# A change to a kernel

A Trainium2 kernel in raw Bass. Each change is traced through the code before it is run; then its result is given, and at the end why.

## The inputs

From the reference program:

~~~python
D_MODEL = 1024
BATCH = 1
SEQ = 256
DEPTH = 2
N_MIXERS = 3
CHUNK = 128
Q_BLOCK = 128
NORM_EPS = 1e-6
MEM_TOKENS = 256
MEM_HEADS = 4
MEM_HEAD_DIM = 128
MEM_WIDTH = MEM_HEADS * MEM_HEAD_DIM
GM_GROUPS = 8
GM_GROUP_DIM = 128
GM_WIDTH = GM_GROUPS * GM_GROUP_DIM
MLA_HEADS = 8
MLA_NOPE = 128
MLA_ROPE = 64
MLA_V = 128
MLA_Q_LORA = 768
MLA_KV_LORA = 256
ROPE_THETA = 10000.0
ML_HEADS = 4
ML_DV = 256
ML_DK = 128
CONV_K = 4
FF_DENSE = 2816
N_EXPERTS = 8
TOP_K = 2
FF_EXPERT = 1792
kernel_name = 'hybrid_gmlp_mla_mlstm_memory_moe_trunk'
~~~

The reference program's inputs, by name, type and shape:

~~~text
x: float32 [1, 256, 1024]
mem: float32 [1, 256, 1024]
positions: int32 [1, 256]
attn_norm: float32 [2, 1024]
mem_norm: float32 [2, 1024]
w_mem_kv: float32 [2, 1024, 1024]
ffn_norm: float32 [2, 1024]
final_norm: float32 [1024]
gm_w_in: float32 [1, 1024, 2560]
gm_v_norm: float32 [1, 1024]
gm_w_s: float32 [1, 8, 128, 128]
gm_b_s: float32 [1, 8, 128]
gm_w_out: float32 [1, 1536, 1024]
mla_w_in: float32 [1, 1024, 1600]
mla_q_norm: float32 [1, 768]
mla_w_uq: float32 [1, 768, 1536]
mla_kv_norm: float32 [1, 256]
mla_w_ukv: float32 [1, 256, 2048]
mla_w_out: float32 [1, 1536, 1024]
ml_w_in: float32 [0, 1024, 3592]
ml_conv_w: float32 [0, 4, 1024]
ml_conv_b: float32 [0, 1024]
ml_gate_b: float32 [0, 8]
ml_h_norm: float32 [0, 1024]
ml_w_out: float32 [0, 1536, 1024]
ff_w_gate: float32 [1, 1024, 2816]
ff_w_up: float32 [1, 1024, 2816]
ff_w_down: float32 [1, 2816, 1024]
moe_w_router: float32 [1, 1024, 8]
moe_b_router: float32 [1, 8]
moe_w_gate: float32 [1, 8, 1024, 1792]
moe_w_up: float32 [1, 8, 1024, 1792]
moe_w_down: float32 [1, 8, 1792, 1024]
~~~

## The kernel

This version passes the check below. Parts that the changes do not touch are left out, as marked.

~~~python
import numpy as np
import concourse.bass as bass
from concourse import mybir
from contextlib import ExitStack
F32 = mybir.dt.float32
F32R = mybir.dt.float32r
I32 = mybir.dt.int32
ALU = mybir.AluOpType
ACT = mybir.ActivationFunctionType
AX = mybir.AxisListType
P = 128
D = 1024
SEQ = 256
NT = SEQ // P
# ... lines 15 to 18 left out
NG = GM // P
# ... lines 20 to 27 left out
E = 8
FE = 1792
EB = FE // P
ECH = FE // 2
EN = ECH // 2
EPS = 1e-6
# ... lines 34 to 38 left out
CAT = KD + MH
# ... lines 40 to 49 left out
    for _ in range(3):
# ... lines 51 to 55 left out
def build(nc, x, mem, positions, attn_norm, mem_norm, w_mem_kv, ffn_norm, final_norm,
# ... lines 57 to 60 left out
    def rows(w, k0, k, c0, n):
        return w[k0 * P:(k0 + k) * P, c0:c0 + n].rearrange("(k p) n -> p k n", p=P)
    units = []
    def add(w, k0, k, c0, n):
# ... lines 65 to 92 left out
    for h0, n_heads, c0, c1 in ((0, HEADS, NOPE, QK), (0, 4, 0, NOPE), (4, 4, 0, NOPE)):
# ... lines 94 to 98 left out
    U_MOE = len(units)
# ... lines 100 to 113 left out
    def n_pieces(u, it=0):
# ... lines 115 to 121 left out
    A_OF = numbered(("q0", 2), ("gv0", 1), ("k0", 2), ("v0", 1), ("gv1", 1), ("gu", 2), ("mix", 2),
# ... lines 123 to 131 left out
    A_FF = [A_OF["ff0"], A_OF["ff1"]]
# ... lines 133 to 135 left out
    A_RT = A_OF["router"]
# ... lines 137 to 139 left out
                    ("att1 last", 1), ("lat", 12), ("fn1", 4), ("experts", 0))
    T_X = [T_OF["x0"], T_OF["x1"]]
    T_MEM = [T_OF["mem0"], T_OF["mem1"]]
    T_WS, T_U = T_OF["ws"], T_OF["u"]
    T_FN = [T_OF["fn0"], T_OF["fn1"]]
    T_FH = [T_OF["fh0"], T_OF["fh1"]]
    T_C, T_ROPE = T_OF["c"], T_OF["rope"]
# ... lines 147 to 153 stand in the diff
    N_MEM, N_X, N_FN, N_CQ, N_CKV, N_FINAL = (0, 3), (1, 4), (2, 7), 5, 6, 8
    MEM_GROUPS = [(t, (2 * i, 2 * i + 1), SEQ) for t in range(NT) for i in range(2)]
    LAT_GROUPS = [(t, hs, n) for i in (0, 4)
                  for t, hs, n in ((0, tuple(range(i, i + 4)), P),
                                   (1, (i, i + 1), SEQ), (1, (i + 2, i + 3), SEQ))]
    class Heads:
        def __init__(self, groups, s0, t0, last_out, cat0, values):
# ... lines 161 to 167 left out
    with ctx:
        def sb(name, shape, dt=F32):
            return ctx.enter_context(nc.sbuf_tensor(name, shape, dt))
        def sem(name):
            return ctx.enter_context(nc.semaphore(name))
# ... lines 173 to 175 left out
        xT = [sb(f"xT_{s}", [P, CAT * SEQ], F32R) for s in ("hi", "lo")]
        wk = [sb(f"wk_{s}", [P, 3072], F32R) for s in ("hi", "lo")]
        sel = sb("sel", [P, NT * P], F32R)
        selT = sb("selT", [P, NT * P], F32R)
        h = sb("h", [P, NT, D])
        R1 = sb("R1", [P, 2048])
        R2 = sb("R2", [P, 2048])
        R3 = sb("R3", [P, 4096])
        GB1 = sb("GB1", [P, D])
        GB2 = sb("GB2", [P, D])
# ... lines 186 to 189 left out
        ones = sb("ones", [P, P])
# ... lines 191 to 198 left out
        ssum = sb("ssum", [P, 9, 2])
        rstd = sb("rstd", [P, 9, 2])
        vss = sb("vss", [P, NT, NG])
        vrs = sb("vrs", [P, NT, NG])
        mhalf = sb("mhalf", [P, NT * NG])
# ... lines 204 to 212 left out
        top = sb("top", [P, NT, 8])
        which = sb("which", [P, NT, 8], mybir.dt.uint32)
        half_sum = sb("half_sum", [P, NT, 2])
        ahead = sb("ahead", [P, NT, E])
        rt = sb("rt", [P, 12, NT, E])
        r1 = sb("r1", [P, 10, NT])
        rsm = sb("rsm", [P, NT * 32])
        nround = sb("nround", [P, 1], I32)
        slot_of = sb("slot_of", [P, NT, E])
# ... lines 222 to 228 left out
        A = [[ctx.enter_context(nc.psum_tensor(f"A{p}{t}", [P, 512], F32)) for t in range(2)]
             for p in range(2)]
        T = [ctx.enter_context(nc.psum_tensor(f"T{b}", [P, 512], F32)) for b in range(2)]
        S = [ctx.enter_context(nc.psum_tensor(f"S{b}", [P, 512], F32)) for b in range(2)]
# ... lines 233 to 238 left out
        t_done, s_done = sem("t_done"), sem("s_done")
        mixed_done, route_mm, scat_done = sem("mixed_done"), sem("route_mm"), sem("scat_done")
        a_free = [sem(f"a_free{i}") for i in range(2)]
        t_free = [sem(f"t_free{i}") for i in range(2)]
        s_free = [sem(f"s_free{i}") for i in range(2)]
# ... lines 244 to 250 left out
        rstd_done = sem("rstd_done")
        pool_step = sem("pool_step")
        xn_done = sem("xn_done")
        vss_done, vrs_done, vn_done = sem("vss_done"), sem("vrs_done"), sem("vn_done")
        max_done = sem("max_done")
        exp_done = sem("exp_done")
        prob_done = sem("prob_done")
# ... lines 258 to 270 stand in the diff
        xs_hi, xs_done = sem("xs_hi"), sem("xs_done")
        act_step = sem("act_step")
        dve_step = sem("dve_step")
        out_done = sem("out_done")
        block = ctx.enter_context(nc.Block())
        xTv = [a[:, :].rearrange("p (k s) -> p k s", s=SEQ) for a in xT]
        wkv = [a[:, 0:FB * SEQ].rearrange("p (k s) -> p k s", s=SEQ) for a in wk]
        xg = [a[:, 0:KD * P] for a in xT]
        hT = [a[:, KD * P:KD * P + EB * P] for a in xT]
        xs = [a[:, 0:NT * D].rearrange("p (t d) -> p t d", t=NT) for a in wk]
        ys = [a[:, NT * D:NT * D + D] for a in wk]
        xrow, yrow = R1[:, 0:D], R1[:, D:2 * D]
        xn = R1[:, :].rearrange("p (t d) -> p t d", t=NT)
        gu = xn
        lat = xn
# ... lines 286 to 290 left out
        mk = R3[:, 0:1024].rearrange("p (h s) -> p h s", h=MH)
        mv = R3[:, 1024:2048].rearrange("p (t n) -> p t n", t=NT)
        mq = R3[:, 2048:3072].rearrange("p (h s) -> p h s", h=MH)
        wsT = R3[:, 3072:4096].rearrange("p (g s) -> p g s", g=NG)
        kn = R3[:, 0:2048].rearrange("p (h s) -> p h s", h=HEADS)
        lv = R3[:, 2048:4096].rearrange("p (t n) -> p t n", t=NT)
        fhid = R3[:, 0:NT * FHALF].rearrange("p (t n) -> p t n", t=NT)
        esilu = R3[:, 0:ECH]
        ehid = R3[:, ECH:2 * ECH]
        wsr = R3[:, 0:1024].rearrange("p (g s) -> p g s", g=NG)
# ... lines 301 to 306 stand in the diff
        qr = GB1[:, :].rearrange("p (t h r) -> p t h r", t=NT, h=HEADS)
        qrT = GB2[:, :].rearrange("p (i s) -> p i s", i=4)
        tmp = R3[:, 3072:4096].rearrange("p (i t h r) -> p i t h r", i=4, t=NT, h=4)
        junk, junk_v, junk_end = R3[:, 3072:4096], R3[:, 2048:3072], R1[:, D:2 * D]
        mem_heads = [Heads(MEM_GROUPS, S_MEM[i], T_OF[f"att{i}"], last, KD, mv)
                     for i, last in enumerate((T_OF["att0"] + 7, T_OF["att1 last"]))]
        lat_heads = Heads(LAT_GROUPS, S_LAT, T_OF["lat"], T_OF["lat"] + 11, 0, lv)
# ... lines 314 to 320 left out
        def _(sp):
            def load(u, src):
# ... lines 323 to 327 left out
                if u in (U_QR, *U_UQ):
                    dst = dst.rearrange("p (k h c) -> p k h c", k=k, h=src.shape[2])
                    for kk in range(k):
                        done = raw_full if kk == k - 1 else blocks_in
                        sp.dma_start(dst[:, kk], src[:, kk]).then_inc(done[u % RAW], 16)
                else:
                    sp.dma_start(dst.rearrange("p (k n) -> p k n", n=n), src
                                 ).then_inc(raw_full[u % RAW], 16)
            sp.dma_start(GB2[0:1, :], attn_norm[0:1, :]).then_inc(gb2_first, 16)
            for half in range(2):
                cols = slice(half * 512, (half + 1) * 512)
                sp.dma_start(h[:, :, cols], x[0][:, cols].rearrange("(t p) d -> p t d", p=P)
# ... lines 340 to 354 left out
            def expert_loads(e, ve):
                for j in range(MU):
                    u = U_MOE + j
                    at, half = (u % RAW) * UNIT, UNIT // 2
                    for i in range(2):
                        sp.wait_ge(lo_done, n_pieces(u - RAW, ve) + FINE // 2 * (i + 1))
                        dst = raw[:, at + i * half:at + (i + 1) * half]
                        if j < 8:
                            w = (moe_w_gate, moe_w_up)[j // 2 % 2]
                            k0, c0 = 4 * (j % 2) + 2 * i, ECH * (j // 4)
                            src = w[0, bass.ds(e, 1), k0 * P:(k0 + 2) * P, c0:c0 + ECH]
# ... lines 366 to 368 left out
                        else:
                            c, c0 = (j - 8) // 2, (2 * (j % 2) + i) * half
                            src = moe_w_down[0, bass.ds(e, 1), c * ECH:(c + 1) * ECH, :]
                            sp.dma_start(dst, src.rearrange("e (p k) n -> p (e k n)", p=P)[:, c0:c0 + half]
                                         ).then_inc(half_full[u % RAW][i], 16)
                    if j == 5:
                        for b in range(2):
                            sp.wait_ge(s_free[b], ve + S_MOE // 2 + 1)
                        sp.dma_start(slots[bass.ds(ve, 1)].rearrange("b p d -> p (b d)"), yrow
                                     ).then_inc(y_stored, 16)
                    if j == 9:
                        sp.wait_ge(xg_in, 16 * 2 * NT)
                        sp.wait_ge(t_done, ve * PER_T + T_MOE + 2)
# ... lines 382 to 385 left out
            sp.wait_ge(route_done, 1)
# ... lines 387 to 390 left out
            for t in range(NT):
                sp.wait_ge(xn_done, XN_OF["final"] + t + 1)
                sp.dma_start(out[0, t * P:(t + 1) * P, :], xn[:, t]).then_inc(out_done, 16)
            sp.wait_ge(out_done, 16 * NT)
        @block.tensor
        def _(pe):
# ... lines 397 to 400 left out
            def t_job(j):
                if j >= 2:
                    pe.wait_ge(t_free[j % 2], 2 * (j // 2))
                return T[j % 2]
            def s_job(j):
                if j >= 2:
                    pe.wait_ge(s_free[j % 2], j // 2)
                return S[j % 2]
# ... lines 409 to 442 left out
            def heads_T(u, j, acts, late=(), between=None):
                bank = a_job(j)[0]
# ... lines 445 to 450 left out
            def transposes(j, blocks):
                bank = t_job(j)
                for i, b in enumerate(blocks):
                    last = nc.tensor.transpose(bank[:, i * P:(i + 1) * P], b, ident[:, :])
                last.then_inc(t_done, 1)
# ... lines 456 to 463 left out
            def attend(a, g, scores):
                if g + 1 < a.n:
                    t, hs, n = a.groups[g + 1]
                    bank = s_job(a.s0 + g + 1)
# ... lines 468 to 473 left out
                if g >= 1:
                    t, hs, n = a.groups[g - 1]
                    transposed(a.t_prob(g - 1))
                    bank = t_job(a.t_out(g - 1))
# ... lines 478 to 485 left out
                    last.then_inc(t_done, 1)
# ... lines 487 to 574 left out
            for hf in range(2):
                gu_units, down_units = U_FF[hf]
                j0, tj = A_FF[hf], T_FH[hf]
# ... lines 578 to 691 left out
            def logits(t, half):
                transposed(T_FN[1] + 2 * t + half)
                if t == 0 and half == 0:
                    a_job(A_RT)
                    pe.wait_ge(router_set, 1)
                for kk in range(4 * half, 4 * half + 4):
                    last = nc.tensor.matmul(A[A_RT % 2][t][:, 0:E], xnT[:, kk, t * P:(t + 1) * P], wr[:, kk, :],
# ... lines 699 to 704 stand in the diff
                      (1, 0, 2): lambda: (transposed(att.t_out(5)), turn_h(0, 1)),
                      (1, 1, 2): lambda: turn_h(1, 0),
                      (1, 1, 3): lambda: (logits(0, 0), logits(0, 1))}
            for t in range(NT):
                for c in range(2):
                    u = U_OUT[1][2][c]
                    for kk in range(4):
                        if (t, c, kk) in beside:
                            beside[t, c, kk]()
                        if t == 0:
                            split_ready(u, kk)
                        last = three(pair[c][t][:, :], [a[:, 4 + kk, t * P:(t + 1) * P] for a in xTv],
# ... lines 717 to 746 stand in the diff
                    j = tj + b
                    pe.wait_ge(t_free[j % 2], ve * PER_T + 2 * (j // 2))
                    for i in range(4):
# ... lines 750 to 760 stand in the diff
            last.then_inc(sel_turned, 1)
            def scatter(t):
                for c in range(2):
                    s = S_MOE + 2 + 2 * t + c
                    pe.wait_ge(s_free[s % 2], rounds * (PER_S // 2) + s // 2)
                    for n in range(2):
                        last = nc.tensor.matmul(S[s % 2][:, :], selT[:, t * P:(t + 1) * P],
# ... lines 768 to 770 left out
            def hidden_expert(ve, units4, j, before_second):
                pe.wait_ge(a_free[j % 2], ve * 4 + 2 * (j // 2))
                for n, u in enumerate(units4):
                    if n:
                        before_second()
                    for kk in range(4):
# ... lines 777 to 779 left out
                        for b in range(2):
                            mov = (part(hi, u, kk, b * EN, EN), part(lo, u, kk, b * EN, EN))
                            last = three(A[j % 2][b][:, 0:EN], stat, mov, k == 0, k == 7)
                    last.then_inc(used, 1)
            def hidden_T_expert(ve, c, tj):
                j = A_MOE + 2 * c + 1
                pe.wait_ge(a_free[j % 2], ve * 4 + 2 * (j // 2 + 1))
                for n, nb_ in enumerate((4, 3)):
                    j = tj + n
# ... lines 789 to 793 left out
                    last.then_inc(t_done, 1)
            def down(ve, i):
                u, c, second = U_MOE + 8 + i, i // 2, i % 2
                if i == 0:
                    for s in (S_MOE + 2, S_MOE + 3):
                        pe.wait_ge(s_free[s % 2], ve * (PER_S // 2) + s // 2)
# ... lines 800 to 810 left out
            pe.wait_ge(route_done, 1)
            rounds = pe.value_load(nround[0:1, 0:1], min_val=E, max_val=2 * E)
            t1 = T_MOE + 2
            with pe.Fori(0, rounds) as ve:
                U = U_MOE
                def gathered(b):
                    pe.wait_ge(t_free[(T_MOE + b) % 2], ve * PER_T + 2 * ((T_MOE + b) // 2 + 1))
# ... lines 818 to 840 left out
        def _(act):
            def act_copy(out, in_):
                return nc.scalar.activation(out, in_, ACT.Copy)
            def split(u, it=0, ids=None):
                n = len(bounds(u)) - 1
                if u < U_MOE:
                    act.wait_ge(raw_full[u % RAW], 16 * (u // RAW + 1))
                if u in (U_QR, *U_UQ):
                    act.wait_ge(blocks_in[u % RAW], 16 * (QL // P - 1))
                if u >= SPLIT:
                    act.wait_ge(used, it * MU + u - SPLIT + 1)
                for i in range(n) if ids is None else ids:
                    if u >= U_MOE and i % (n // 2) == 0:
                        act.wait_ge(half_full[u % RAW][i // (n // 2)],
                                    it * (16 * MU // RAW) + 16 * ((u - U_MOE) // RAW + 1))
                    act_copy(piece(hi, SPLIT, u, i), piece(raw, RAW, u, i)).then_inc(hi_done, 1)
            def square_sums(n, src, n_cols=D, c0=0, scratch=junk):
                for t in range(NT):
                    if n or t:
                        act.wait_ge(ssum_done, 2 * n + t)
                    nc.scalar.activation(scratch[:, 0:n_cols], src[:, t, c0:c0 + n_cols], ACT.Square,
                                         accum_out=ssum[:, n, t:t + 1]).then_inc(ssum_done, 1)
            def t_bank(j, n=4):
                act.wait_ge(t_done, j + 1)
                return T[j % 2][:, 0:n * P].rearrange("p (k s) -> p k s", k=n)
            def t_hi(j, out, n=4):
                act_copy(out, t_bank(j, n)).then_inc(t_free[j % 2], 1)
# ... lines 868 to 874 left out
            def attend(a, g, scale_of):
                if g + 1 < a.n:
# ... lines 877 to 879 left out
                    if g >= 1:
                        act.wait_ge(t_done, a.t_prob(g - 1) + 1)
                    for i in range(len(hs)):
                        last = nc.scalar.activation(PP[:, (g + 1) % 2, i * n:(i + 1) * n],
                                                    S[gg % 2][:, i * n:(i + 1) * n], ACT.Exp,
                                                    bias=nb[:, gg, i:i + 1], scale=scale_of(t),
                                                    accum_out=den[:, gg, i:i + 1])
                    last.then_inc(s_free[gg % 2], 1)
                if 0 <= g < a.n:
                    j = a.t_prob(g)
                    if g >= 2:
                        act.wait_ge(t_done, a.t_out(g - 2) + 1)
                    act_copy(PPT[:, g % 2, :].rearrange("p (k s) -> p k s", k=4), t_bank(j)
                             ).then_inc(t_free[j % 2], 2)
                if g >= 1:
                    t, hs, _ = a.groups[g - 1]
# ... lines 896 to 916 left out
            def gelu(u, j, dst, i):
                act.wait_ge(used, u + 1)
                for t in range(NT):
                    nc.scalar.activation(dst[:, t, i * 512:(i + 1) * 512], A[j % 2][t][:, :], ACT.Gelu,
                                         scale=scaled(N_X[0], t)).then_inc(a_free[j % 2], 1)
# ... lines 922 to 924 left out
            act.wait_ge(rstd_done, N_X[0] + 1)
# ... lines 926 to 935 left out
            act_copy(mv[:, 0, :], A[j % 2][0][:, :]).then_inc(a_free[j % 2], 1)
# ... lines 937 to 968 left out
            act.wait_ge(rstd_done, N_FN[0] + 1)
            for hf in range(2):
                gu_units, down_units = U_FF[hf]
                j0, tj = A_FF[hf], T_FH[hf]
# ... lines 973 to 975 left out
                for c in range(4):
# ... lines 977 to 982 left out
                    for t in range(NT):
                        nc.scalar.activation(fsilu[:, t, :], A[j % 2][t][:, 0:FCH], ACT.Silu,
                                             scale=scaled(N_FN[0], t)).then_inc(a_free[j % 2], 1)
# ... lines 986 to 1011 left out
            act_copy(mv[:, 0, :], A[j % 2][0][:, :]).then_inc(a_free[j % 2], 1)
            half_hi(T_X[1], wkv, 1)
            split(U_V1[1] + 2)
            act.wait_ge(rstd_done, N_X[1] + 1)
            for i, (c0, n) in enumerate(C_CHUNKS):
                j = A_C + i
                act.wait_ge(used, U_C[i] + 1)
                if c0 + n > D:
                    nc.scalar.activation(kraw[:, 0, :], A[j % 2][0][:, D - c0:n], ACT.Copy,
                                         scale=scaled(N_X[1], 0))
                    n = D - c0
                nc.scalar.activation(lat[:, 0, c0:c0 + n], A[j % 2][0][:, 0:n], ACT.Copy,
                                     scale=scaled(N_X[1], 0)).then_inc(a_free[j % 2], 1)
# ... lines 1025 to 1049 left out
            def keys_values(i):
                u, j = U_UKV[i], A_UKV + 2 * i
                act.wait_ge(used, u + 1)
                act_copy(kn[:, 4 * i:4 * i + 2, :], A[j % 2][0][:, :].rearrange("p (h s) -> p h s", h=2)
                         ).then_inc(a_free[j % 2], 1)
                j += 1
                act_copy(lv[:, 0, i * 512:(i + 1) * 512], A[j % 2][0][:, :]).then_inc(a_free[j % 2], 1)
            act.wait_ge(s_done, S_MEM[1] + 4)
            keys_values(0)
            for t in range(NT):
                act_copy(qrT[:, :, t * P:(t + 1) * P], t_bank(T_ROPE + t)
                         ).then_inc(t_free[(T_ROPE + t) % 2], 2)
            j = T_ROPE + 2
            act.wait_ge(t_done, j + 1)
            act_copy(krT[:, :, :].rearrange("p b s -> p (b s)"), T[j % 2][:, :]).then_inc(t_free[j % 2], 2)
# ... lines 1065 to 1076 left out
            def router_in(t, half):
                j = T_FN[1] + 2 * t + half
                act_copy(xnT[:, 4 * half:4 * half + 4, t * P:(t + 1) * P], t_bank(j)
                         ).then_inc(t_free[j % 2], 2)
            def half_square(t, half):
                j, n = A_OUT[1] + half, N_FN[1]
                act.wait_ge(a_free[j % 2], 2 * (j // 2) + t + 1)
                if half or t:
                    act.wait_ge(half_summed, t + half)
                if t:
# ... lines 1087 to 1093 stand in the diff
                    act.wait_ge(rstd_done, N_FN[1] + 1)
                else:
                    act.wait_ge(rstd_0, 1)
                nc.scalar.activation(xs[0][:, t, :], xn[:, t, :], ACT.Copy, scale=scaled(N_FN[1], t)
                                     ).then_inc(xs_hi, 1)
            router_in(0, 0)
# ... lines 1100 to 1115 stand in the diff
                    act.wait_ge(t_done, it * PER_T + j + 1)
                    act_copy(xg[0][:, b * 512:(b + 1) * 512], T[j % 2][:, :]).then_inc(t_free[j % 2], 1)
            def output_rows(c, ve):
                act.wait_ge(used, ve * MU + U_MOE)
                if c == 0:
                    act.wait_ge(y_stored, ve * 16 + 16)
                act_copy(yrow[:, c * 512:(c + 1) * 512], S[(S_MOE + c) % 2][:, :]
                         ).then_inc(s_free[(S_MOE + c) % 2], 1)
            def output_hi(c):
                act.wait_ge(used, rounds * MU + U_MOE)
                act_copy(ys[0][:, c * 512:(c + 1) * 512], S[(S_MOE + c) % 2][:, :]).then_inc(y_hi, 1)
            def silu(c, ve):
                act.wait_ge(used, ve * MU + U_MOE + 4 * c + 2)
                j = A_MOE + 2 * c - 1
                act.wait_ge(a_free[j % 2], ve * 4 + 2 * (j // 2 + 1))
                j = A_MOE + 2 * c
                for b in range(2):
                    nc.scalar.activation(esilu[:, b * EN:(b + 1) * EN], A[j % 2][b][:, 0:EN], ACT.Silu
                                         ).then_inc(a_free[j % 2], 1)
            def hidden_hi(c, tj, ve):
                for n, blocks in enumerate((4, 3)):
                    j, at = tj + n, (7 * c + 4 * n) * P
# ... lines 1138 to 1145 stand in the diff
                                     ).then_inc(rows_ready, 1)
            act.wait_ge(rows_ready, NT)
            act.wait_ge(sel_turned, 1)
            act_copy(selT[:, :], S[S_MOE % 2][:, 0:NT * P]).then_inc(selT_set, 1)
            act.wait_ge(route_done, 1)
            rounds = act.value_load(nround[0:1, 0:1], min_val=E, max_val=2 * E)
            U, t1 = U_MOE, T_MOE + 2
# ... lines 1153 to 1175 left out
            for t in range(NT):
                for c in range(2):
                    s = S_MOE + 2 + 2 * t + c
                    act.wait_ge(s_free[s % 2], rounds * (PER_S // 2) + s // 2 + 1)
                if t:
                    act.wait_ge(ssum_done, 2 * N_FINAL + 1)
                nc.scalar.activation(junk_end, h[:, t, :], ACT.Square,
                                     accum_out=ssum[:, N_FINAL, t:t + 1]).then_inc(ssum_done, 1)
        @block.vector
        def _(dve):
            steps = [0]
            def step(ins):
                steps[0] += 1
                ins.then_inc(dve_step, 1)
                dve.wait_ge(dve_step, steps[0])
            def split(u, it=0, ids=None):
                for i in range(len(bounds(u)) - 1) if ids is None else ids:
                    dve.wait_ge(hi_done, n_pieces(u, it) + i + 1)
                    nc.vector.tensor_tensor(piece(lo, SPLIT, u, i), piece(raw, RAW, u, i),
                                            piece(hi, SPLIT, u, i).bitcast(F32), ALU.subtract
                                            ).then_inc(lo_done, 1)
            def normalise(n, src, dst, gain):
                dve.wait_ge(rstd_done, n + 1)
                for t in range(NT):
                    nc.vector.scalar_tensor_tensor(dst[:, t, :], src[:, t, :], rstd[:, n, t:t + 1],
                                                   gain[:, :], ALU.mult, ALU.mult).then_inc(xn_done, 1)
            def times_gain(half, gain):
                cols = slice(half * 512, (half + 1) * 512)
                times_row(half, gain[:, cols])
            def times_row(half, row):
                cols = slice(half * 512, (half + 1) * 512)
# ... lines 1207 to 1209 left out
            def memory_scale(layer):
                dve.wait_ge(rstd_done, N_X[layer] + 1)
                step(nc.vector.tensor_scalar(qscale[:, layer, :], rstd[:, N_X[layer], :], MEM_SCALE, None,
                                             ALU.mult))
            def t_lo(j, out, hi_part, n=4):
                dve.wait_ge(t_free[j % 2], 2 * (j // 2) + 1)
                nc.vector.tensor_tensor(out, T[j % 2][:, 0:n * P].rearrange("p (k s) -> p k s", k=n),
                                        hi_part.bitcast(F32), ALU.subtract).then_inc(t_free[j % 2], 1)
# ... lines 1218 to 1221 left out
            def maxima(a, g, scale_of, causal):
                if g + 1 < a.n:
                    t, hs, n = a.groups[g + 1]
                    gg = a.s0 + g + 1
                    bank = S[gg % 2][:, :].rearrange("p (h s) -> p h s", h=len(hs))
# ... lines 1227 to 1232 left out
                    nc.vector.tensor_scalar(nb[:, gg, 0:len(hs)], mx[:, gg, 0:len(hs)], scale_of(t), None,
                                            ALU.mult).then_inc(max_done, 1)
                if g >= 1:
                    t, hs, _ = a.groups[g - 1]
# ... lines 1237 to 1239 left out
            def probabilities(a, g):
                if g + 1 < a.n:
                    t, hs, n = a.groups[g + 1]
                    gg = a.s0 + g + 1
                    dve.wait_ge(s_free[gg % 2], gg // 2 + 1)
                    step(nc.vector.reciprocal(rden[:, gg, 0:len(hs)], den[:, gg, 0:len(hs)]))
                    p = PP[:, (g + 1) % 2, :].rearrange("p (h s) -> p h s", h=len(hs))
                    nc.vector.tensor_tensor(p, p, rden[:, gg, 0:len(hs)].unsqueeze(2).to_broadcast(
                        [P, len(hs), n]), ALU.mult).then_inc(prob_done, 1)
# ... lines 1249 to 1256 left out
            def memory_values(layer, us):
                j = A_V[layer]
                dve.wait_ge(used, us[1] + 1)
                nc.vector.tensor_copy(mv[:, 1, :], A[j % 2][1][:, :]).then_inc(a_free[j % 2], 1)
            def add_residual(j, c0, n, u):
                dve.wait_ge(used, u + 1)
                for t in range(NT):
                    nc.vector.tensor_tensor(h[:, t, c0:c0 + n], A[j % 2][t][:, 0:n], h[:, t, c0:c0 + n],
                                            ALU.add).then_inc(a_free[j % 2], 1)
# ... lines 1266 to 1285 left out
            for i in range(2):
                j = T_WS + i
                dve.wait_ge(t_done, j + 1)
# ... lines 1289 to 1360 left out
            dve.wait_ge(rstd_done, N_FN[0] + 1)
            def rotary_angles():
# ... lines 1363 to 1369 left out
                for i, quarter in enumerate((np.pi / 2, 0.0)):
# ... lines 1371 to 1375 left out
                    src = ang
                    for c in two_pi_parts():
                        step(nc.vector.scalar_tensor_tensor(csv, turns, -c, src, ALU.mult, ALU.add))
                        src = csv
# ... lines 1380 to 1384 left out
            for hf in range(2):
                gu_units, down_units = U_FF[hf]
                j0, tj = A_FF[hf], T_FH[hf]
# ... lines 1388 to 1433 left out
            for i, (c0, n) in enumerate(C_CHUNKS):
# ... lines 1435 to 1440 left out
                nc.vector.tensor_scalar(lat[:, 1, c0:c0 + n], A[j % 2][1][:, 0:n], rstd[:, N_X[1], 1:2], None,
                                        ALU.mult).then_inc(a_free[j % 2], 1)
                split(U_C[i] + 2)
            dve.wait_ge(rstd_done, N_CKV + 1)
# ... lines 1445 to 1493 left out
            def keys_values(i):
                u, j = U_UKV[i], A_UKV + 2 * i
                dve.wait_ge(used, u + 1)
                nc.vector.tensor_copy(kn[:, 4 * i + 2:4 * i + 4, :],
                                      A[j % 2][1][:, :].rearrange("p (h s) -> p h s", h=2)
                                      ).then_inc(a_free[j % 2], 1)
                j += 1
                nc.vector.tensor_copy(lv[:, 1, i * 512:(i + 1) * 512], A[j % 2][1][:, :]
# ... lines 1502 to 1515 left out
            def add_tile(t, c):
                j = A_OUT[1] + c
                if t:
                    dve.wait_ge(used, U_OUT[1][2][c] + 1)
                else:
                    dve.wait_ge(tile_out, c + 1)
                cols = slice(c * 512, (c + 1) * 512)
                nc.vector.tensor_tensor(h[:, t, cols], A[j % 2][t][:, :], h[:, t, cols], ALU.add
                                        ).then_inc(a_free[j % 2], 1)
            def gain_tile(t, c):
                j = A_OUT[1] + c
# ... lines 1527 to 1536 stand in the diff
                j = A_RT
                if t:
                    dve.wait_ge(rstd_done, N_FN[1] + 1)
                else:
                    dve.wait_ge(rstd_0, 1)
                dve.wait_ge(route_mm, t + 1)
                nc.vector.scalar_tensor_tensor(lg[:, t, :], A[j % 2][t][:, 0:E], rstd[:, N_FN[1], t:t + 1],
                                               br[:, :], ALU.mult, ALU.add).then_inc(a_free[j % 2], 1)
                dve.wait_ge(a_free[j % 2], 2 * (j // 2) + t + 1)
                step(nc.vector.max(top[:, t, :], lg[:, t, :]))
                step(nc.vector.max_index(which[:, t, :], top[:, t, :], lg[:, t, :]))
                step(nc.vector.tensor_tensor(rt[:, 3:5, t, :], lane[:, :].unsqueeze(1).to_broadcast([P, 2, E]),
                                             which[:, t, 0:2].unsqueeze(2).to_broadcast([P, 2, E]), ALU.is_equal))
                nc.vector.tensor_tensor(mask[:, t, :], oh1[:, t, :], oh2[:, t, :], ALU.add).then_inc(mask_done, 1)
            add_tile(0, 0)
            add_tile(0, 1)
            dve.wait_ge(gb1_in, 80)
            gain_tile(0, 0)
# ... lines 1555 to 1581 stand in the diff
                    dve.wait_ge(t_free[j % 2], it * PER_T + 2 * (j // 2) + 1)
                    nc.vector.tensor_tensor(xg[1][:, cols], T[j % 2][:, :], xg[0][:, cols].bitcast(F32),
                                            ALU.subtract).then_inc(t_free[j % 2], 1)
            def output_lo(c):
                dve.wait_ge(y_hi, c + 1)
                cols = slice(c * 512, (c + 1) * 512)
                nc.vector.tensor_tensor(ys[1][:, cols], S[(S_MOE + c) % 2][:, :], ys[0][:, cols].bitcast(F32),
                                        ALU.subtract).then_inc(s_free[(S_MOE + c) % 2], 1)
            def add_rows(k, t):
                step(nc.vector.scalar_tensor_tensor(h[:, t, :], y_from[k][t], gate_row[:, k, t:t + 1],
                                                    h[:, t, :], ALU.mult, ALU.add))
            def add_outputs(t):
                for c in range(2):
                    s = S_MOE + 2 + 2 * t + c
                    dve.wait_ge(scat_done, 2 * t + c + 1)
                    cols = slice(c * 512, (c + 1) * 512)
                    nc.vector.scalar_tensor_tensor(h[:, t, cols], S[s % 2][:, :], gate_last[:, t:t + 1],
                                                   h[:, t, cols], ALU.mult, ALU.add).then_inc(s_free[s % 2], 1)
            def multiply(c, ve, t_before):
                jg, ju = A_MOE + 2 * c, A_MOE + 2 * c + 1
                dve.wait_ge(used, ve * MU + U_MOE + 4 * c + 4)
                dve.wait_ge(a_free[jg % 2], ve * 4 + 2 * (jg // 2 + 1))
                dve.wait_ge(t_done, ve * PER_T + t_before)
                for b in range(2):
                    cols = slice(b * EN, (b + 1) * EN)
                    nc.vector.tensor_tensor(ehid[:, cols], A[ju % 2][b][:, 0:EN], esilu[:, cols],
                                            ALU.mult).then_inc(a_free[ju % 2], 1)
            def hidden_lo(c, tj, ve):
                for n, blocks in enumerate((4, 3)):
                    j, at = tj + n, (7 * c + 4 * n) * P
                    dve.wait_ge(t_free[j % 2], ve * PER_T + 2 * (j // 2) + 1)
# ... lines 1613 to 1621 stand in the diff
            dve.wait_ge(rt_exp, 1)
            step(nc.vector.tensor_scalar(r1[:, 4, :], r1[:, 3, :], 1.0, None, ALU.add))
            step(nc.vector.reciprocal(r1[:, 5, :], r1[:, 4, :]))
            step(nc.vector.tensor_tensor(r1[:, 6, :], r1[:, 3, :], r1[:, 5, :], ALU.mult))
            dve.wait_ge(row_to_set, 1)
            step(nc.vector.tensor_tensor(gate_row[:, :, :], rowf[:, 1], r1[:, 5:7, :], ALU.mult))
            step(nc.vector.tensor_tensor(r1[:, 0, :], oh1[:, :, E - 1], r1[:, 5, :], ALU.mult))
            step(nc.vector.tensor_tensor(r1[:, 1, :], oh2[:, :, E - 1], r1[:, 6, :], ALU.mult))
            step(nc.vector.tensor_tensor(gate_last[:, :], r1[:, 0, :], r1[:, 1, :], ALU.add))
            dve.wait_ge(route_done, 1)
            rounds = dve.value_load(nround[0:1, 0:1], min_val=E, max_val=2 * E)
            U, t1 = U_MOE, T_MOE + 2
# ... lines 1634 to 1662 left out
            for t in range(NT):
                dve.wait_ge(rstd_done, N_FINAL + t + 1)
                nc.vector.scalar_tensor_tensor(xn[:, t, :], h[:, t, :], rstd[:, N_FINAL, t:t + 1],
                                               GB2[:, :], ALU.mult, ALU.mult).then_inc(xn_done, 1)
        @block.gpsimd
        def _(pool):
            steps = [0]
            def step(ins):
                steps[0] += 1
                ins.then_inc(pool_step, 1)
                pool.wait_ge(pool_step, steps[0])
            def gain(dst, vector, done, n=D):
                pool.dma_start(dst, vector.partition_broadcast(P)).then_inc(done, 16)
            def inverse_rms(out, sums, n_values, done, cols):
                step(nc.gpsimd.tensor_scalar(out, sums, 1.0 / n_values, EPS, ALU.mult, ALU.add))
                nc.gpsimd.tensor_tensor(out, out, mhalf[:, 0:cols], ALU.pow).then_inc(done, 1)
# ... lines 1679 to 1681 left out
            nc.gpsimd.memset(ones[:, :], 1.0).then_inc(ones_set, 1)
# ... lines 1683 to 1697 left out
            nc.gpsimd.memset(sel[:, :].bitcast(F32), 0.0).then_inc(zero_set, 1)
# ... lines 1699 to 1712 left out
            inverse_rms(vrs[:, :, :].rearrange("p t g -> p (t g)"), vss[:, :, :].rearrange("p t g -> p (t g)"),
# ... lines 1714 to 1716 left out
            norm(N_FN[0])
# ... lines 1718 to 1726 left out
            gain(GB1[:, QL:D], mla_kv_norm[0], gb1_in)
            norm(N_CQ, QL)
            norm(N_CKV, KVL)
            pool.wait_ge(t_done, T_ROPE + 2)
            gain(GB1[:, :], ffn_norm[1], gb1_in)
            pool.wait_ge(gcol_in, 16)
            pool.wait_ge(rout_in, 32)
            nc.gpsimd.tensor_tensor(wr[:, :, :], wr[:, :, :], gcol[:, :].unsqueeze(2).to_broadcast([P, KD, E]),
                                    ALU.mult).then_inc(router_set, 1)
            pool.wait_ge(t_done, T_FN[1])
            gain(GB2[:, :], final_norm, gb2_in)
            n = N_FN[1]
# ... lines 1739 to 1753 stand in the diff
            step(nc.gpsimd.tensor_scalar(r1[:, 8, 0:1], r1[:, 7, 1:2], -float(P) / E, None, ALU.mult))
            step(nc.gpsimd.tensor_scalar(slot_last[:, :], slot_of[:, :, E - 1], r1[:, 8, 0:1], None, ALU.add))
            pool.wait_ge(t_done, T_ROPE + 3)
            for t in range(NT):
                last = nc.gpsimd.tensor_scalar(sel_end[:, t * P:(t + 1) * P], iota, slot_last[:, t:t + 1], None,
                                               ALU.is_equal)
            last.then_inc(sel_done, 1)
            rowv, rowk = rt[:, 6], rt[:, 7:9]
            step(nc.gpsimd.tensor_scalar(rowv, slot_of[:, :, :], P - 0.5, float(P * (E - 1)), ALU.is_gt, ALU.mult))
            step(nc.gpsimd.tensor_tensor(rowv, rowv, slot_of[:, :, :], ALU.add))
            step(nc.gpsimd.tensor_scalar(rt[:, 5, 0, :], lane[:, :], float(P), None, ALU.mult))
            step(nc.gpsimd.tensor_tensor(rowv, rowv, rt[:, 5, 0, :].unsqueeze(1).to_broadcast([P, NT, E]), ALU.add))
            step(nc.gpsimd.tensor_tensor(rowk, oh, rowv.unsqueeze(1).to_broadcast([P, 2, NT, E]), ALU.mult))
            for n in (4, 2):
                step(nc.gpsimd.tensor_tensor(rowk[:, :, :, 0:n], rowk[:, :, :, 0:n], rowk[:, :, :, n:2 * n], ALU.add))
            step(nc.gpsimd.tensor_tensor(rowf[:, 0], rowk[:, :, :, 0], rowk[:, :, :, 1], ALU.add))
            step(nc.gpsimd.tensor_scalar(row_to[:, :, :], rowf[:, 0], float(P), None, ALU.add))
            step(nc.gpsimd.tensor_scalar(r1[:, 8, 1:2], r1[:, 7, 1:2], float(P), float(P * (E - 1)), ALU.mult, ALU.add))
            step(nc.gpsimd.tensor_scalar(row_kept[:, :, :], rowf[:, 0], r1[:, 8, 1:2], None, ALU.is_lt))
            nc.gpsimd.tensor_scalar(rowf[:, 1], rowf[:, 0], r1[:, 8, 1:2], None, ALU.is_lt).then_inc(row_to_set, 1)
# ... lines 1774 to 1781 left out
            pool.wait_ge(route_done, 1)
            rounds = pool.value_load(nround[0:1, 0:1], min_val=E, max_val=2 * E)
            pool.wait_ge(xg_in, 16 * 2 * NT)
            pool.wait_ge(y_stored, rounds * 16 + 16)
            step(nc.gpsimd.tensor_tensor(row_from[:, :, :], row_to[:, :, :], row_kept[:, :, :], ALU.mult))
# ... lines 1787 to 1812 left out
~~~

## The check

Each version is built for the chip and then run in the instruction-level simulator with its race detector on. The run must end, and the outputs must be finite and agree with the reference within bounds. A version can fail by a data race, a semaphore race, a deadlock, NaN or inf, wrong values, a read of memory that it has not written, or a refusal by the build. The simulator fills memory that was never written with NaN and refuses most reads of bytes that still belong to an earlier tile.

## Change 1, to the kernel above

~~~diff
--- before.py
+++ after.py
@@ -147,7 +147,8 @@
     T_MOE = T_OF["experts"]
     S_MEM = [0, 4]
     S_LAT = 8
-    S_MOE = 14
+    S_GATHER = 14
+    S_MOE = 16
     slots = nc.dram_tensor("slots", (BLOCKS, P, D), F32, kind="Internal").ap()
     slot_rows = slots.rearrange("b p d -> (b p) d")
     XN_OF = numbered(("x0", 4), ("mem0", 2), ("fn0", 4), ("mem1", 2), ("x1", 4), ("fn1", 4), ("final", NT))
@@ -258,13 +259,14 @@
         rope_ang, rope_cs, rope_done = sem("rope_ang"), sem("rope_cs"), sem("rope_done")
         kr_copied = sem("kr_copied")
         c_ready = sem("c_ready")
-        rt_exp_in, rt_exp = sem("rt_exp_in"), sem("rt_exp")
+        rt_exp = sem("rt_exp")
         mask_done, route_done = sem("mask_done"), sem("route_done")
         sel_done, sel_turned, selT_set = sem("sel_done"), sem("sel_turned"), sem("selT_set")
         zero_set, zero_in, row_to_set = sem("zero_set"), sem("zero_in"), sem("row_to_set")
         tile_out, half_summed, rstd_0, gcol_in = (sem("tile_out"), sem("half_summed"), sem("rstd_0"),
                                                   sem("gcol_in"))
         router_set, ahead_set = sem("router_set"), sem("ahead_set")
+        row_mm, xfirst_done = sem("row_mm"), sem("xfirst_done")
         rows_ready, xg_in, xrow_in = sem("rows_ready"), sem("xg_in"), sem("xrow_in")
         y_stored, y_back = sem("y_stored"), sem("y_back")
         y_hi = sem("y_hi")
@@ -301,6 +303,7 @@
         PP = R1[:, 0:1024].rearrange("p (a b) -> p a b", a=2)
         PPT = R1[:, 1024:2048].rearrange("p (a b) -> p a b", a=2)
         iota = R3[:, 3072:3072 + P]
+        xfirst = R3[:, 2 * ECH:2 * ECH + D]
         sel_end = kr[:, 0].rearrange("p t s -> p (t s)")
         rows_n = R2[:, :].rearrange("p (t d) -> p t d", t=NT)
         y_from = [[R2[:, 0:D], R2[:, D:2 * D]], [R3[:, 2 * ECH:2 * ECH + D], GB1[:, :]]]
@@ -699,6 +702,9 @@
                                             start=kk == 0, stop=kk == KD - 1)
                 if half:
                     last.then_inc(route_mm, 1)
+            def spin(n, bank):
+                for _ in range(n):
+                    nc.tensor.matmul(bank[:, :], xT[0][:, 0:P], xT[0][:, 0:512], start=True, stop=True)
             rows_4()
             pair = [A[(A_OUT[1] + c) % 2] for c in range(2)]
             beside = {(1, 0, 0): lambda: (transposed(att.t_out(4)), turn_h(0, 0)),
@@ -717,30 +723,40 @@
                                      (part(hi, u, kk, 0, 512), part(lo, u, kk, 0, 512)), False, kk == 3)
                     last.then_inc(used if t else tile_out, 1)
             logits(1, 0)
+            spin(1, S[1])
             turn_h(1, 1)
+            spin(3, S[1])
+            logits(1, 1)
             pair, total = a_job(A_RT + 1), A[A_RT % 2][0][:, E:2 * E]
             mask = rt[:, 0]
             pe.wait_ge(mask_done, 1)
             nc.tensor.matmul(pair[0][:, 0:E], tris[:, :], mask[:, 0, :], start=True, stop=True)
             nc.tensor.matmul(pair[1][:, 0:E], ones[:, :], mask[:, 0, :], start=True, stop=False)
-            nc.tensor.matmul(total, ones[:, :], mask[:, 0, :], start=True, stop=False)
-            logits(1, 1)
+            spin(5, S[1])
             pe.wait_ge(mask_done, 2)
             nc.tensor.matmul(pair[1][:, 0:E], tris[:, :], mask[:, 1, :], start=False, stop=True
                              ).then_inc(route_mm, 1)
-            nc.tensor.matmul(total, ones[:, :], mask[:, 1, :], start=False, stop=True
-                             ).then_inc(route_mm, 1)
-            def gather(tj):
-                for b in range(2):
-                    bank = t_job(tj + b)
-                    for i in range(4):
-                        d = 4 * b + i
-                        for n, (src, t) in enumerate(((xs[0], 0), (xs[1], 0), (xs[0], 1), (xs[1], 1))):
-                            if b == 0 and i == 0 and n == 3:
-                                pe.wait_ge(xs_done, NT)
-                            last = nc.tensor.matmul(bank[:, i * P:(i + 1) * P], src[:, t, d * P:(d + 1) * P],
-                                                    sel[:, t * P:(t + 1) * P], start=n == 0, stop=n == 3)
-                    last.then_inc(t_done, 1)
+            for t in range(NT):
+                last = nc.tensor.matmul(total, ones[:, :], mask[:, t, :], start=t == 0, stop=t == NT - 1)
+            last.then_inc(route_mm, 1)
+            spin(3, S[1])
+            for b in range(2):
+                bank, cols = s_job(S_GATHER + b), slice(b * 512, (b + 1) * 512)
+                for n, (src, t) in enumerate(((xs[0], 0), (xs[0], 1), (xs[1], 0), (xs[1], 1))):
+                    if b == 0 and n < 2:
+                        pe.wait_ge(xs_hi, t + 1)
+                        pe.wait_ge(sel_done, t + 1)
+                    if n == 2 and b == 0:
+                        pe.wait_ge(xs_done, 1)
+                    if n == 3:
+                        pe.wait_ge(xs_done, 2 + b)
+                    last = nc.tensor.matmul(bank[:, :], sel[:, t * P:(t + 1) * P], src[:, t, cols],
+                                            start=n == 0, stop=n == 3)
+                last.then_inc(row_mm, 1)
+            for b in range(2):
+                pe.wait_ge(xfirst_done, b + 1)
+                transposes(T_MOE + b, [xfirst[:, (4 * b + i) * P:(4 * b + i + 1) * P] for i in range(4)])
+            spin(2, A[A_RT % 2][1])
             def turn_rows(tj, ve):
                 pe.wait_ge(xrow_in, ve * 16 + 16)
                 for b in range(2):
@@ -750,11 +766,7 @@
                         last = nc.tensor.transpose(T[j % 2][:, i * P:(i + 1) * P],
                                                    xrow[:, (4 * b + i) * P:(4 * b + i + 1) * P], ident[:, :])
                     last.then_inc(t_done, 1)
-            pe.wait_ge(xs_done, 1)
-            pe.wait_ge(xs_hi, NT)
-            pe.wait_ge(sel_done, 1)
-            gather(T_MOE)
-            pe.wait_ge(sel_done, 2)
+            pe.wait_ge(sel_done, NT + 1)
             bank = s_job(S_MOE)
             for t in range(NT):
                 last = nc.tensor.transpose(bank[:, t * P:(t + 1) * P], sel_end[:, t * P:(t + 1) * P], ident[:, :])
@@ -1087,7 +1099,8 @@
                     act.wait_ge(ssum_done, 2 * n + t)
                 done = ssum_done if half else half_summed
                 nc.scalar.activation(junk[:, half * 512:(half + 1) * 512], h[:, t, half * 512:(half + 1) * 512],
-                                     ACT.Square, accum_out=half_sum[:, t, half:half + 1]).then_inc(done, 1)
+                                     ACT.Square, scale=D ** -0.5, accum_out=half_sum[:, t, half:half + 1]
+                                     ).then_inc(done, 1)
             def rows_hi(t):
                 act.wait_ge(xn_done, XN_OF["fn1"] + 2 * t + 2)
                 if t:
@@ -1100,16 +1113,18 @@
             half_square(0, 0)
             router_in(0, 1)
             half_square(0, 1)
+            split(U_MOE, 0, (0,))
             rows_hi(0)
             half_square(1, 0)
             router_in(1, 0)
-            split(U_MOE, 0, (0,))
+            split(U_MOE, 0, (1, 2))
             half_square(1, 1)
             router_in(1, 1)
             rows_hi(1)
-            split(U_MOE, 0, (1, 2, 3))
-            act.wait_ge(rt_exp_in, 1)
-            nc.scalar.activation(r1[:, 3, :], r1[:, 2, :], ACT.Exp).then_inc(rt_exp, 1)
+            split(U_MOE, 0, (3,))
+            def first_rows():
+                act.wait_ge(row_mm, 1)
+                act_copy(xfirst[:, 0:512], S[S_GATHER % 2][:, :]).then_inc(xfirst_done, 1)
             def gathered_hi(tj, it):
                 for b in range(2):
                     j = tj + b
@@ -1138,8 +1153,11 @@
                     act.wait_ge(t_done, ve * PER_T + j + 1)
                     act_copy(hT[0][:, at:at + blocks * P], T[j % 2][:, 0:blocks * P]
                              ).then_inc(t_free[j % 2], 1)
+            first_rows()
             gathered_hi(T_MOE, 0)
             split(U_MOE + 1)
+            act.wait_ge(ahead_set, 1)
+            nc.scalar.activation(r1[:, 3, :], r1[:, 2, :], ACT.Exp).then_inc(rt_exp, 1)
             act.wait_ge(route_mm, NT)
             for t in range(NT):
                 nc.scalar.activation(rows_n[:, t, :], xn[:, t, :], ACT.Copy, scale=scaled(N_FN[1], t)
@@ -1527,10 +1545,10 @@
                 dve.wait_ge(a_free[j % 2], 2 * (j // 2) + t + 1)
                 cols = slice(c * 512, (c + 1) * 512)
                 nc.vector.tensor_tensor(xn[:, t, cols], h[:, t, cols], GB1[:, cols], ALU.mult).then_inc(xn_done, 1)
-            def rows_lo(t):
+            def rows_lo(t, c0, n):
                 dve.wait_ge(xs_hi, t + 1)
-                nc.vector.scalar_tensor_tensor(xs[1][:, t, :], xn[:, t, :], rstd[:, N_FN[1], t:t + 1],
-                                               xs[0][:, t, :].bitcast(F32), ALU.mult, ALU.subtract
+                nc.vector.scalar_tensor_tensor(xs[1][:, t, c0:c0 + n], xn[:, t, c0:c0 + n], rstd[:, N_FN[1], t:t + 1],
+                                               xs[0][:, t, c0:c0 + n].bitcast(F32), ALU.mult, ALU.subtract
                                                ).then_inc(xs_done, 1)
             mask, lg, oh1, oh2 = (rt[:, i] for i in (0, 1, 3, 4))
             def choose(t):
@@ -1555,27 +1573,33 @@
             gain_tile(0, 1)
             add_tile(1, 0)
             gain_tile(1, 0)
-            rows_lo(0)
-            add_tile(1, 1)
+            split(U_MOE, 0, (0,))
+            rows_lo(0, 0, D)
             dve.wait_ge(rout_in, 32)
             choose(0)
+            add_tile(1, 1)
             gain_tile(1, 1)
+            split(U_MOE, 0, (1,))
             choose(1)
+            rows_lo(1, 0, 512)
             dve.wait_ge(mask_done, NT)
             dve.wait_ge(consts, 2)
             j = A_RT + 1
             dve.wait_ge(route_mm, NT + 1)
             for t in range(NT):
-                last = nc.vector.tensor_scalar(sel[:, t * P:(t + 1) * P], iota, A[j % 2][t][:, 0:1],
-                                               mask[:, t, 0:1], ALU.is_equal, ALU.mult)
-            last.then_inc(sel_done, 1)
+                nc.vector.tensor_scalar(sel[:, t * P:(t + 1) * P], iota, A[j % 2][t][:, 0:1],
+                                        mask[:, t, 0:1], ALU.is_equal, ALU.mult).then_inc(sel_done, 1)
+            rows_lo(1, 512, 512)
             dve.wait_ge(route_mm, NT + 2)
+            step(nc.vector.tensor_reduce(r1[:, 7, 0:1], A[A_RT % 2][0][:, E:2 * E], AX.X, ALU.max))
+            step(nc.vector.tensor_scalar(r1[:, 7, 1:2], r1[:, 7, 0:1], P + 0.5, float(E), ALU.is_gt, ALU.mult))
+            nc.vector.tensor_scalar(nround[:, :], r1[:, 7, 1:2], float(E), None, ALU.add).then_inc(route_done, 1)
             for t in range(NT):
                 nc.vector.tensor_copy(ahead[:, t, :], A[j % 2][t][:, 0:E]).then_inc(a_free[j % 2], 1)
-            nc.vector.tensor_reduce(r1[:, 7, 0:1], A[A_RT % 2][0][:, E:2 * E], AX.X, ALU.max).then_inc(ahead_set, 1)
-            dve.wait_ge(ahead_set, 1)
-            nc.vector.tensor_tensor(r1[:, 2, :], top[:, :, 1], top[:, :, 0], ALU.subtract).then_inc(rt_exp_in, 1)
-            rows_lo(1)
+            dve.wait_ge(a_free[j % 2], 2 * (j // 2 + 1))
+            nc.vector.tensor_tensor(r1[:, 2, :], top[:, :, 1], top[:, :, 0], ALU.subtract).then_inc(ahead_set, 1)
+            dve.wait_ge(row_mm, 2)
+            nc.vector.tensor_copy(xfirst[:, 512:D], S[(S_GATHER + 1) % 2][:, :]).then_inc(xfirst_done, 1)
             def gathered_lo(tj, it, banks=(0, 1)):
                 for b in banks:
                     j, cols = tj + b, slice(b * 512, (b + 1) * 512)
@@ -1613,9 +1637,8 @@
                     nc.vector.tensor_tensor(hT[1][:, at:at + blocks * P], T[j % 2][:, 0:blocks * P],
                                             hT[0][:, at:at + blocks * P].bitcast(F32), ALU.subtract
                                             ).then_inc(t_free[j % 2], 1)
-            split(U_MOE, 0, (0,))
             gathered_lo(T_MOE, 0, (0,))
-            split(U_MOE, 0, (1, 2))
+            split(U_MOE, 0, (2,))
             gathered_lo(T_MOE, 0, (1,))
             split(U_MOE, 0, (3,))
             split(U_MOE + 1)
@@ -1739,15 +1762,15 @@
             for t in range(NT):
                 pool.wait_ge(half_summed, t + 1)
                 pool.wait_ge(ssum_done, 2 * n + t + 1)
-                step(nc.gpsimd.tensor_tensor(ssum[:, n, t:t + 1], half_sum[:, t, 0:1], half_sum[:, t, 1:2], ALU.add))
-                inverse_rms(rstd[:, n, t:t + 1], ssum[:, n, t:t + 1], D, rstd_done if t else rstd_0, 1)
+                step(nc.gpsimd.tensor_scalar(rstd[:, n, t:t + 1], half_sum[:, t, 0:1], half_sum[:, t, 1:2], EPS,
+                                             ALU.add, ALU.add))
+                nc.gpsimd.tensor_tensor(rstd[:, n, t:t + 1], rstd[:, n, t:t + 1], mhalf[:, 0:1], ALU.pow
+                                        ).then_inc(rstd_done if t else rstd_0, 1)
             nc.gpsimd.iota(iota, pattern=[[1, P]], base=0, channel_multiplier=0,
                            allow_small_or_imprecise_dtypes=True).then_inc(consts, 1)
             mask, oh = rt[:, 0], rt[:, 3:5]
             pool.wait_ge(mask_done, NT)
             pool.wait_ge(ahead_set, 1)
-            step(nc.gpsimd.tensor_scalar(r1[:, 7, 1:2], r1[:, 7, 0:1], P + 0.5, float(E), ALU.is_gt, ALU.mult))
-            nc.gpsimd.tensor_scalar(nround[:, :], r1[:, 7, 1:2], float(E), None, ALU.add).then_inc(route_done, 1)
             step(nc.gpsimd.tensor_scalar(slot_of[:, :, :], ahead[:, :, :], 1e4, None, ALU.add))
             step(nc.gpsimd.tensor_tensor(slot_of[:, :, :], slot_of[:, :, :], mask, ALU.mult))
             step(nc.gpsimd.tensor_scalar(slot_of[:, :, :], slot_of[:, :, :], -1e4, None, ALU.add))
~~~

### Trace

1. Hunks in order.
- Names: `S_GATHER = 14`, `S_MOE` goes 14 to 16. `rt_exp_in` is dropped. `row_mm` and `xfirst_done` are new. `xfirst` is R3 columns 1792 to 2815.
- PE: `spin` writes S[1] and later `A[A_RT % 2][1]`, reading `xT[0]`. `logits(1, 1)` moves, and `total` is written after both masks. The column gather becomes a row gather into S[0] and S[1], then transposes of `xfirst` into the T banks.
- PE tail: the waits on `xs_done`, `xs_hi` and `sel_done` are regrouped, and `sel_done` is awaited at 3.
- ACT: Square gains `scale=D ** -0.5`. Splits are reordered, `first_rows` is added, and Exp moves behind `ahead_set`.
- DVE: `rows_lo` takes columns, `sel` signals per tile, and `nround` is computed here. The second `xfirst` half is copied here.
- Pool: the mean uses one two-scalar operation, and `nround` leaves.

2. Does the norm keep its value? Squares now carry 1/1024, and Pool forms `half_sum0 + half_sum1 + EPS` before the power. That equals the old mean plus EPS. Pool waits on `half_summed` t+1 and `ssum_done` 2n+t+1 first, and `step` orders the power, so this closes.

3. Do the reordered pieces starve one another? DVE runs `add_tile(1, 0)`, split piece 0, `rows_lo(0)`, `choose(0)`, `add_tile(1, 1)`. `choose(0)` needs `route_mm` 1, from `logits(0, 1)` inside `(1, 1, 3)`. Its `a_job(A_RT)` needs `add_tile(1, 0)`, earlier on DVE. `turn_h(1, 1)` then needs `add_tile(1, 1)`, which needs only already issued PE work. The visible waits form no cycle here.

4. Does `total` spoil live logits? It starts in `A[A_RT % 2][0]` after `mask_done` 2, while `choose(0)` read that bank before mask 1. `choose(1)` reads another bank, `A[A_RT % 2][1]`. `route_mm` runs 1, 2 for logits, 3 for the tris sum, 4 for the total. DVE waits 3 before `sel` and 4 before reducing. That is consistent.

5. Gather arithmetic. With `sel` stationary and `xs[:, t, cols]` moving, the output is [128, 512], one full bank. The n order is hi t0, hi t1, lo t0, lo t1. `xs_done` is 1 after `rows_lo(0, 0, D)`, 2 after `rows_lo(1, 0, 512)`, 3 after the last half. Block 0 waits 1 then 2, block 1 waits 3. Each operand is covered.

6. `sel_done` has increments from DVE (two) and Pool (one). Can Pool meet a PE wait of 1 or 2? Pool first waits `ahead_set`, which DVE raises after both `sel` writes, so Pool's increment is the third. Those waits can be met only by DVE's increments.

7. `xfirst_done`. ACT: `act.wait_ge(row_mm, 1)`, copy S[0] to `xfirst[:, 0:512]`, increment. DVE: `dve.wait_ge(row_mm, 2)`, copy S[1] to `xfirst[:, 512:D]`, increment. PE: b=0 waits `xfirst_done` 1, then transposes columns 0 to 511; b=1 waits 2. Does anything order ACT's increment before DVE's? `row_mm` comes from PE, and both engines can be past their waits at once. DVE waits on nothing that ACT raises after its copy. ACT has `split(U_MOE, 0, (3,))` ahead of `first_rows`, so it may lag. Then DVE's increment makes the count 1, PE passes b=0, and reads columns that ACT has not written. One wait can be met by two different increments. In printed code with two incrementing engines the lower count is chained: `t_lo` waits for the ACT count before adding its own. No such chain exists here.

8. Are the S banks released? `s_job(14)` waits `s_free[0]` 7 and `s_job(15)` waits `s_free[1]` 7. The 4+4+6 attention groups give exactly seven each. Neither reader of the gather increments `s_free`; both raise only `xfirst_done`. PE then reaches `bank = s_job(S_MOE)`, job 16, waiting `s_free[0]` 8. Printed later increments come from `output_rows` and onward. ACT stands before these at `act.wait_ge(sel_turned, 1)`, raised only after job 16. Might an omitted line supply the eighth? The prior code had `expert_loads` wait `ve + 14 // 2 + 1`, or 8 at ve=0, for the copy into `yrow`. An extra early count would have let the store run ahead of that copy. So PE and ACT wait on each other. This point comes later in PE order than step 7.

9. Spins. Those into S[1] follow job 13's Exp, already consumed through the probability chain, and precede job 15 on the same PE. Reads of `xT[0]` there precede any `t_done` for T_MOE. The last, `spin(2, A[A_RT % 2][1])`, follows both transposes. After `t_done` T_MOE+1, ACT's `gathered_hi(T_MOE, 0)` writes `xg[0][:, 0:512]`, the same bytes as `xT[0][:, 0:512]`. PE waits on no `t_free` between, so that read and write are unordered. This is a data race, also after step 7's wait.

10. `xfirst` overlaps `lv` from column 2048, but row gathering follows the attention outputs on PE. `iota` starts at 3072, above 2815. `nround` from DVE is complete before `route_done`. Exp reads `r1[:, 2]` after `ahead_set`, which its own write raises. These accesses are covered.

11. Ranking. Three faults stand. PE meets the ambiguous `xfirst_done` 1 wait first, and its ambiguity does not depend on the schedule. Next comes the `spin(2)` read against ACT's `xg` write. Last is the certain stall at `s_job(16)`, which would be the visible result if neither race were reported while the run advances. With the race detector on, the forecast is a semaphore race on `xfirst_done`, with deadlock the nearest alternative.

Verdict before the run: it fails with a semaphore race (chance of passing: 2 in 100).

### Result

The version failed with a semaphore race.

~~~text
SemaphoreRace: DVE (I-6085) increments semaphore 172:xfirst_done from 1 to 2 and is not ordered after PE (I-3840)'s wait for it >= 1, which can be met by Activation (I-5018) (incremented it to 1) and also by this update: on hardware the wait may pass after either.
~~~

## Trying a fix

Step 7 found this: Activation I-5018 raises `xfirst_done` to 1, DVE I-6085 to 2, and PE I-3840 awaits 1. Separate counts are one cure. `s_free` supplies them and the releases step 8 found missing; `spin(2, ...)` moves ahead of the transposes for step 9's race.

~~~diff
--- before.py
+++ after.py
@@ -267,5 +267,5 @@
                                                   sem("gcol_in"))
         router_set, ahead_set = sem("router_set"), sem("ahead_set")
-        row_mm, xfirst_done = sem("row_mm"), sem("xfirst_done")
+        row_mm = sem("row_mm")
         rows_ready, xg_in, xrow_in = sem("rows_ready"), sem("xg_in"), sem("xrow_in")
         y_stored, y_back = sem("y_stored"), sem("y_back")
@@ -754,8 +754,9 @@
                                             start=n == 0, stop=n == 3)
                 last.then_inc(row_mm, 1)
+            spin(2, A[A_RT % 2][1])
             for b in range(2):
-                pe.wait_ge(xfirst_done, b + 1)
+                s = S_GATHER + b
+                pe.wait_ge(s_free[s % 2], s // 2 + 1)
                 transposes(T_MOE + b, [xfirst[:, (4 * b + i) * P:(4 * b + i + 1) * P] for i in range(4)])
-            spin(2, A[A_RT % 2][1])
             def turn_rows(tj, ve):
                 pe.wait_ge(xrow_in, ve * 16 + 16)
@@ -1125,5 +1126,5 @@
             def first_rows():
                 act.wait_ge(row_mm, 1)
-                act_copy(xfirst[:, 0:512], S[S_GATHER % 2][:, :]).then_inc(xfirst_done, 1)
+                act_copy(xfirst[:, 0:512], S[S_GATHER % 2][:, :]).then_inc(s_free[S_GATHER % 2], 1)
             def gathered_hi(tj, it):
                 for b in range(2):
@@ -1600,5 +1601,6 @@
             nc.vector.tensor_tensor(r1[:, 2, :], top[:, :, 1], top[:, :, 0], ALU.subtract).then_inc(ahead_set, 1)
             dve.wait_ge(row_mm, 2)
-            nc.vector.tensor_copy(xfirst[:, 512:D], S[(S_GATHER + 1) % 2][:, :]).then_inc(xfirst_done, 1)
+            nc.vector.tensor_copy(xfirst[:, 512:D], S[(S_GATHER + 1) % 2][:, :]
+                                  ).then_inc(s_free[(S_GATHER + 1) % 2], 1)
             def gathered_lo(tj, it, banks=(0, 1)):
                 for b in banks:
~~~

Each bank's count goes from 7 to 8 only by its own copy, so PE's waits name one engine each. Job 16 then finds `s_free[0]` at 8, and `output_rows` at round 0 brings both to 9, which `S_MOE // 2 + 1` expects. Its increments follow `sel_turned`, hence PE's waits. The moved `spin` reads `xT[0]` before any `t_done` lets `xg` be written. Left-out users of R3 or of the S counts remain the main risk. Chance of passing: 82 in 100.

The patched version passed the check.

The pass confirms that no wait on the executed paths is left ambiguous and that job 16 finds its bank free; the patched version was not run on a chip. It cures the fault. The rest of the change stays, but `spin(2, ...)` no longer fills PE after the transposes, which now queue behind it. No run tested the spin's move alone. No other printed place needs the same mending. The forecast left the left-out users of R3 and of the S counts open.

## Why change 1 failed

The rule behind the message: an increment that a wait does not count, but that could meet it in place of one that it counts, must be ordered after the wait, or after the increments that the wait counted. Before the change no wait on the gather broke this: the gather went straight into the T banks, where `t_done` has one source, PE, and DVE waits for ACT's count in `t_free` before adding its own.

A chip would be harmed (not run): if DVE finishes first, PE transposes columns 0 to 511 of `xfirst` before ACT has written them. The code settles this, since engines meet only through semaphores.

The trace in hindsight. Step 7 decided it. Its remark that printed code with two incrementing engines chains the lower count is too wide: in `keys_values` ACT and DVE both raise `a_free[j % 2]` for one job with no chain between them. Its finding on `xfirst_done` does not rest on that remark. The failing run settles only step 7: step 8's stall (`s_job(S_MOE)` waits for 8 with 7 given) and step 9's `spin(2, ...)` on `xT[0]` against `xg[0]` were not reported by any run. The patched version has neither: both copies now release `s_free`, and that spin stands ahead of the transposes whose `t_done` lets ACT write `xg[0]`. Step 3's `turn_h` dependence, step 8's seven releases from the attention groups and step 9's remark on job 13's Exp rest partly on left-out lines.

To carry over. When a change splits a buffer's filling between two engines that raise one semaphore, check every wait below the full count: each increment that it does not count, but that could meet it in place of one that it counts, must be ordered after the wait or after the increments that it counts. When new jobs join a rotating bank sequence, check also that the bank's free count is raised for each of them once its readers are done.
